# A change to a kernel

A Trainium2 kernel in raw Bass. Each change is traced through the code before it is run; then its result is given, and at the end why.

## The inputs

From the reference program:

~~~python
D_MODEL = 2048
BATCH = 1
SEQ = 512
DEPTH = 1
CHUNK = 64
Q_BLOCK = 128
N_MIXERS = 3
N_HEADS = 4
HEAD_DIM = 256
ATTN_WIDTH = N_HEADS * HEAD_DIM
DIFF_QK_DIM = HEAD_DIM // 2
D_FF = -(-8 * D_MODEL // (3 * 256)) * 256
RMS_EPS = 1e-6
DIFF_EPS = 1e-5
ALIBI_MAX_EXP = 8.0
HI = lax.Precision.HIGHEST
kernel_name = "chunk_causal_hybrid_fox_stickbreak_diffattn"
_drawn_inputs = setup_inputs
def setup_inputs(seed: int = 0) -> dict:
    key = jax.random.key(seed)
    keys = jax.random.split(key, 20)
    D, H, A = D_MODEL, N_HEADS, ATTN_WIDTH
    n_fox = len(range(0, DEPTH, N_MIXERS))
    n_sb = len(range(1, DEPTH, N_MIXERS))
    n_diff = len(range(2, DEPTH, N_MIXERS))
    def nrm(i, shape, scale):
        return jax.random.normal(keys[i], shape, jnp.float32) * scale
    return {
        "x": nrm(0, (BATCH, SEQ, D), 1.0),
        "norm_mix": 1.0 + nrm(1, (DEPTH, D), 0.02),
        "fox_w_in": nrm(2, (n_fox, D, 3 * A + H), D ** -0.5),
        "fox_b_f": 2.0 + nrm(3, (n_fox, H), 0.5),
        "fox_w_out": nrm(4, (n_fox, A, D), A ** -0.5),
        "sb_w_in": nrm(5, (n_sb, D, 3 * A), D ** -0.5),
        "sb_w_out": nrm(6, (n_sb, A, D), A ** -0.5),
        "diff_w_in": nrm(7, (n_diff, D, 3 * A), D ** -0.5),
        "diff_lambda_q1": nrm(8, (n_diff, DIFF_QK_DIM), 0.1),
        "diff_lambda_k1": nrm(9, (n_diff, DIFF_QK_DIM), 0.1),
        "diff_lambda_q2": nrm(10, (n_diff, DIFF_QK_DIM), 0.1),
        "diff_lambda_k2": nrm(11, (n_diff, DIFF_QK_DIM), 0.1),
        "diff_subln": 1.0 + nrm(12, (n_diff, HEAD_DIM), 0.02),
        "diff_w_out": nrm(13, (n_diff, A, D), A ** -0.5),
        "norm_ffn": 1.0 + nrm(14, (DEPTH, D), 0.02),
        "ffn_w_gate_up": nrm(15, (DEPTH, D, 2 * D_FF), D ** -0.5),
        "ffn_w_down": nrm(16, (DEPTH, D_FF, D), D_FF ** -0.5),
        "final_norm": 1.0 + nrm(17, (D,), 0.02),
    }
def setup_inputs(seed=0):
    import zlib
    import numpy as np
    out = dict(_drawn_inputs(seed))
    spreads = {}
    factors = {'norm_mix': 4.331, 'norm_ffn': 4.0, 'final_norm': 2.822}
    for name, (base, spread) in spreads.items():
        noise = np.random.default_rng([zlib.crc32(name.encode()), seed]).standard_normal(out[name].shape)
        drawn = base * np.exp(spread * noise) if base else spread * noise
        out[name] = __import__('jax').numpy.asarray(drawn.astype(out[name].dtype))
    for name, factor in factors.items():
        out[name] = (out[name] * factor).astype(out[name].dtype)
    return out
~~~

## The kernel

This version passes the check below. Parts that the changes do not touch are left out, as marked.

~~~python
from contextlib import ExitStack
import concourse.bass as bass
from concourse import mybir
F32 = mybir.dt.float32
F32R = mybir.dt.float32r
ALU = mybir.AluOpType
ACT = mybir.ActivationFunctionType
AX = mybir.AxisListType.X
P = 128
SLAB = 2048
RAW = 3
RING = 2
BANK = 512
RMS_EPS = 1e-6
FLT_MAX = 3.4028234e38
QK, VV = 4, 2
PER_HEAD = QK + VV
PASSES = ((0, 0), (0, 1), (1, 0))
class At:
    def __init__(self, off, per=0, i=0):
        assert per % (RAW * RING) == 0
        self.off, self.per, self.i = off, per, i
        self.raw, self.ring = off % RAW, off % RING
    def count(self, more=0):
        return self.per * self.i + (self.off + more)
    def landed(self):
        return (16 * (self.per // RAW)) * self.i + 16 * (self.off // RAW + 1)
    def plus(self, j):
        return At(self.off + j, self.per, self.i)
HALF = 256
QK8 = 8
PART = 1024
G0_PARTS, G_PARTS = 26, 36
G0_PRODUCTS, G_PRODUCTS = 22, 32
G0_HIGHS, G_HIGHS = 18, 28
def counted(first, per, r, more):
    return more if r is None else per * r + (first + more)
class Unit:
    def __init__(self, r, u):
        self.r, self.u = r, u
        self.nth = u - 2 if r is None else u
        self.first = 4 + 7 * self.nth if r is None else 7 * u
    def part(self, e):
        return counted(G0_PARTS, G_PARTS, self.r, self.first + e + 1)
# ... lines 45 to 51 stand in the diff
        return counted(4, 8, self.r, 2 * self.nth + j)
    def silu(self, j):
        return 2 + 2 * self.nth + j if self.r is None else 8 * self.r + (6 + 2 * self.nth + j)
    def act(self):
        return counted(4, 4, self.r, self.u + 1)
LOADS_0 = {("B11", 2): (0, 1), ("B12", 2): (1, 1), ("B22", 2): (4, 2), ("B21", 2): (5, 2),
           ("B11", 3): (2, 2), ("B12", 3): (3, 2), ("B22", 3): (4, 3), ("B21", 3): (5, 3),
           ("gate", 0): (2, 1), ("gate", 1): (3, 1), ("up", 0): (4, 1), ("up", 1): (5, 1),
           ("down", 0): (1, 2), ("down", 1): (0, 2), ("down", 2): (4, 4), ("down", 3): (3, 3),
           ("down", 4): (5, 4), ("down", 5): (2, 3), ("down", 6): (4, 5), ("down", 7): (3, 4)}
LOADS = {("B11", 0): (0, 1), ("B12", 0): (1, 1), ("B22", 0): (4, 1), ("B21", 0): (5, 1),
         ("B11", 1): (2, 1), ("B12", 1): (3, 1), ("B22", 1): (4, 2), ("B21", 1): (5, 2),
         ("B11", 2): (0, 2), ("B12", 2): (1, 2), ("B22", 2): (4, 3), ("B21", 2): (5, 3),
         ("B11", 3): (2, 2), ("B12", 3): (3, 2), ("B22", 3): (4, 4), ("B21", 3): (5, 4),
         ("down", 0): (1, 3), ("down", 1): (0, 3), ("down", 2): (4, 5), ("down", 3): (3, 3),
         ("down", 4): (5, 5), ("down", 5): (2, 3), ("down", 6): (4, 6), ("down", 7): (3, 4)}
SLOT_LOADS_0 = (2, 2, 3, 4, 5, 4)
SLOT_LOADS = (3, 3, 3, 4, 6, 5)
def fox_layer(nc, x, norm_mix, w_in, b_f, w_out, norm_ffn, w_gu, w_down, norm_out, out):
    _, S, D = x.shape
    H = b_f.shape[1]
    A = w_out.shape[1]
    HD = A // H
    F = w_down.shape[1]
    NT, ND = S // P, D // P
    NH = HD // P
    NK = A // P
    NC = D // BANK
    OWN = (3, 2)
    G = 4
    GROUPS = F // P // G
    FFN = 3 * G
    SCALE = HD ** -0.5
    FIRST_WO = PER_HEAD * H
    FIRST_FFN = FIRST_WO + 2 * NC
    SLABS = FIRST_FFN + FFN * GROUPS
    TRI = NT * (NT + 1) // 2 * P
    assert S == BANK and ND * P == SLAB and NC == NT == G == 4 and NH == 2 and GROUPS * G * P == F
# ... lines 90 to 100 left out
    with ExitStack() as ctx:
        def sb(name, shape, dt=F32):
            return ctx.enter_context(nc.sbuf_tensor(name, shape, dt))
        def sem(name):
            return ctx.enter_context(nc.semaphore(name))
# ... lines 106 to 109 left out
        hT = [sb(f"hT_{n}", [P, ND, S], F32R) for n in ("hi", "lo")]
        split = [sb(f"split_{n}", [P, RING, SLAB], F32R) for n in ("hi", "lo")]
        raw = sb("raw", [P, RAW, SLAB])
        oT = [sb(f"oT_{n}", [P, NK, S], F32R) for n in ("hi", "lo")]
        with ExitStack() as later:
            def over(name, cols, dt=F32):
                return later.enter_context(nc.sbuf_tensor(name, [P, cols], dt))
            xres_flat = over("xres", NT * D)
            s3 = [over(f"s3_{n}", 4 * S, F32R) for n in ("hi", "lo")]
            qq = over("qq", 2 * HALF)
            cc = over("cc", S)
            ga = over("ga", S)
        with ExitStack() as later:
            over("under_gain", NT * D)
            gain = over("gain", D)
        with ExitStack() as later:
            over("under_sy", NT * D + 3 * S)
            sy = over("sy", S)
            over("under_sz", 3 * S)
            sz = over("sz", S)
        xres = xres_flat[:].rearrange("p (t d) -> p t d", d=D)
        qk = [[sb(f"{w}T_{n}", [P, NH, S], F32R) for n in ("hi", "lo")] for w in "qk"]
        v = [sb(f"v_{n}", [P, NT, HD], F32R) for n in ("hi", "lo")]
        pT = [sb(f"pT_{n}", [P, TRI], F32R) for n in ("hi", "lo")]
        vT = sb("vT", [P, NH, S])
        decay_h = sb("decay_h", [P, S], F32R)
        tmp = sb("tmp", [P, 4, BANK])
        decay_t = sb("decay_t", [P, S], F32R)
        decay_s = sb("decay_s", [P, S], F32R)
        bound = sb("bound", [P, P])
        wf = sb("wf", [P, ND, H])
        rows = sb("rows", [P, H, 4])
        row_of = sb("row_of", [P, 8])
        head_of = sb("head_of", [P, H])
        bf_all = sb("bf_all", [P, H])
        bf = sb("bf", [P, 1])
        negmax = sb("negmax", [P, NT])
        rowsum = sb("rowsum", [P, NT])
        rinv = sb("rinv", [P, NT])
# ... lines 149 to 154 stand in the diff
        rstd = sb("rstd", [P, NT])
        warm = f32(decay_s[:])
        ps = ctx.enter_context(nc.psum_tensor("ps", [P, 8, BANK], F32))
        PROJ = (0, 1)
        PVB = (2, 3)
        GATE = PVB[0]
        SC = (4, 5, 6, 7)
        YB = ((0, 1, 7, 4), (2, 3, 5, 6))
        GU = ((2, 3), (0, 1))
        def flat(t):
            return t[:, :, :].rearrange("p a b -> p (a b)")
        h_ffn = [flat(t).rearrange("p (h k t) -> p h k t", k=ND, t=HALF) for t in hT]
        def quarter(part, h, second):
            return flat(hT[part])[:, (2 * h + second) * SLAB:(2 * h + second + 1) * SLAB]
        aT = [quarter(part, 1, 0).rearrange("p (f s) -> p f s", s=S) for part in range(2)]
        A11, A12, A22, S1, S2, S3, S4 = (
            [quarter(part, 0, 0) for part in range(2)], [quarter(part, 0, 1) for part in range(2)],
            [quarter(part, 1, 1) for part in range(2)],
            [flat(oT[part])[:, 0:SLAB] for part in range(2)], [flat(oT[part])[:, SLAB:2 * SLAB] for part in range(2)],
            [s3[part][:, :] for part in range(2)], [split[part][:, 1, :] for part in range(2)])
        A21 = [quarter(part, 1, 0) for part in range(2)]
        SEVEN = ((A11, 0), (S1, 1), (S2, 0), (S4, 2), (S3, 0), (A12, 3), (A22, 0))
        def bank_of(u, which):
            return (PROJ + PVB)[(u + which) % 4]
        def slot(n):
            return flat(raw)[:, n * PART:(n + 1) * PART]
        def ring(part, n):
            return split[part][:, 0, (n % 2) * PART:(n % 2 + 1) * PART]
        def parts(r, more):
            return counted(G0_PARTS, G_PARTS, r, more)
        def products_done(r, more):
            return counted(G0_PRODUCTS, G_PRODUCTS, r, more)
        def highs(r, more):
            return counted(G0_HIGHS, G_HIGHS, r, more)
        def y_before(r):
            return NT * NC if r is None else NT * NC * r + 2 * NT * NC
        def n_unit_parts(r):
            return G0_HIGHS if r is None else G_HIGHS
        def place(r, name, i):
            return (LOADS_0 if r is None else LOADS)[name, i]
        def wait_loaded(eng, r, name, i):
            n, nth_load = place(r, name, i)
            eng.wait_ge(part_in[n], 16 * nth_load if r is None else (16 * SLOT_LOADS[n]) * r
                        + 16 * (SLOT_LOADS_0[n] + nth_load))
        def units(r):
            return [Unit(r, u) for u in range(2 if r is None else 0, G)]
# ... lines 201 to 213 left out
        var_step = sem("var_step")
        rstd_ready = sem("rstd_ready")
        h_ready = sem("h_ready")
        scaled = sem("scaled")
        h_pool = sem("h_pool")
        weighted = sem("weighted")
        out_act = sem("out_act")
        out_dve = sem("out_dve")
        h_turned = sem("h_turned")
        hT_hi = sem("hT_hi")
        hT_done = sem("hT_done")
        pad_hi = sem("pad_hi")
        pad_lo = sem("pad_lo")
        warmed = sem("warmed")
        f_done = sem("f_done")
        gate_v = sem("gate_v")
        gate_s = sem("gate_s")
        qk_hi = sem("qk_hi")
        qk_done = sem("qk_done")
        v_taken = sem("v_taken")
        decay_ready = sem("decay_ready")
        s_done = sem("s_done")
        masked = sem("masked")
        max_ready = sem("max_ready")
        exp_done = sem("exp_done")
        inv_ready = sem("inv_ready")
        p_ready = sem("p_ready")
        vt_done = sem("vt_done")
        v_hi = sem("v_hi")
        v_ready = sem("v_ready")
        pt_done = sem("pt_done")
        pt_hi = sem("pt_hi")
        pt_ready = sem("pt_ready")
        pv_done = sem("pv_done")
# ... lines 248 to 253 stand in the diff
        product = sem("product")
        s_sum = sem("s_sum")
        s_hi = sem("s_hi")
        s_lo = sem("s_lo")
        q_copied = sem("q_copied")
        combined = sem("combined")
        y_done = sem("y_done")
        added = sem("added")
        silu_done = sem("silu_done")
        a_done = sem("a_done")
        a_hi = sem("a_hi")
        a_ready = sem("a_ready")
        block = ctx.enter_context(nc.Block())
        def tmp_row(tb):
            return tmp[:, :, :].rearrange("p a b -> p (a b)")[:, p_at[tb]:p_at[tb] + (tb + 1) * P]
        def pad(part):
            return oT[0][:, part * 4:(part + 1) * 4, :].rearrange("p a b -> p (a b)").rearrange(
                "p (k n) -> p k n", n=P)
        def own_chunks(norm, tb, q):
            return NT * sum(OWN[:norm]) + OWN[norm] * tb + q + 1
        def shared_chunks(norm, tb, q):
            return NT * (norm * NC - sum(OWN[:norm])) + (NC - OWN[norm]) * tb + q - OWN[norm] + 1
        def wait_normalised(eng, norm, tb, q):
            if q < OWN[norm]:
                eng.wait_ge(h_ready, own_chunks(norm, tb, q))
            else:
                eng.wait_ge(h_pool, shared_chunks(norm, tb, q))
        DOWN = [(cb, tb) for cb in range(NC) for tb in range(NT)]
        LAST_DOWN = DOWN[:NT * (NC - 2)] + [(2, 0), (2, 1), (3, 0), (3, 1), (2, 2), (3, 2), (2, 3), (3, 3)]
        def nth(cb, tb, last=True):
            return (LAST_DOWN if last else DOWN).index((cb, tb)) + 1
        def down_bank(cb, tb, last):
            return (PROJ + PVB)[tb] if last and cb == NC - 1 else SC[tb]
        def finish_before(cb, tb, finish):
# ... lines 288 to 292 left out
        def squared(cb, tb):
            return NT + NT * NC + nth(cb, tb)
# ... lines 295 to 325 left out
        def _(sp):
            def load(at, view, source, first=False):
                if not first:
                    sp.wait_ge(lo_ready, at.count(1 - RAW))
                sp.dma_start(view, source).then_inc(raw_in[at.raw], 16)
# ... lines 331 to 339 left out
            for tb in range(NT):
                sp.dma_start(xres[:, tb, :], x_v[:, tb, :]).then_inc(x_in[tb], 16)
                if tb == 0:
                    sp.dma_start(gain[:], norm_mix.rearrange("a d -> (a d)").partition_broadcast(P)
                                 ).then_inc(gain_in, 16)
                if tb == 1:
                    with nc.allow_non_contiguous_dma(reason="the gate's four columns"):
                        sp.dma_start(wf[:], w_in_v[:, :, 3 * A:3 * A + H]).then_inc(wf_in, 16)
            sp.dma_start(bf_all[:], b_f.rearrange("a h -> (a h)").partition_broadcast(P)).then_inc(bf_in, 16)
            load_head(0)
            with sp.Fori(1, H) as h:
# ... lines 351 to 357 left out
            def load_part(r, name, i):
                n, _ = place(r, name, i)
                if name == "down":
                    cb, second = divmod(i, 2)
                    k = 2 * second if r is None else G * r + (G + 2 * second)
                    source = w_down_v[:, bass.ds(k, 2), cb * BANK:(cb + 1) * BANK]
                    view = slot(n).rearrange("p (k n) -> p k n", n=BANK)
                else:
                    if r is None and name in ("gate", "up"):
                        up, second, u = name == "up", i, 1
                    else:
                        up, second, u = name in ("B12", "B22"), name in ("B21", "B22"), i
                    col = u * P + up * F if r is None else (G * P) * r + (G * P + u * P + up * F)
                    source = w_gu_v[:, QK8 * second:QK8 * second + QK8, bass.ds(col, P)]
                    view = slot(n).rearrange("p (k n) -> p k n", n=P)
                sp.dma_start(view, source).then_inc(part_in[n], 16)
            def load_units(r):
                every = units(r)
                if r is None:
                    sp.wait_ge(lo_ready, FIRST_FFN)
                    load_part(r, "gate", 0)
                    load_part(r, "gate", 1)
                    sp.wait_ge(lo_ready, FIRST_FFN + 1)
                    load_part(r, "up", 0)
                    load_part(r, "up", 1)
                    sp.wait_ge(lo_ready, FIRST_FFN + 2)
                    load_part(r, "B11", 2)
                    load_part(r, "B12", 2)
                    for n, (name, u) in enumerate((("B11", 3), ("B12", 3), ("B22", 2), ("B21", 2))):
                        sp.wait_ge(t_lo, n + 1)
                        load_part(r, name, u)
                else:
                    for n, name, u in ((1, "B12", 0), (2, "B11", 0), (5, "B21", 0), (6, "B11", 1), (7, "B22", 0),
                                       (8, "B12", 1)):
                        sp.wait_ge(t_lo, parts(r, n - 8))
# ... lines 393 to 404 stand in the diff
                        load_part(r, *(("down", 1) if end else ("B11", u + 2)))
            def is_last(r):
                return isinstance(r, int) and r == GROUPS - 2
# ... lines 408 to 418 stand in the diff
                for i in (6, 7):
                    sp.wait_ge(t_lo, parts(r, n_unit_parts(r) + i - 3))
                    load_part(r, "down", i)
            def load_last(cb):
                n = LAST_RAW[cb]
                sp.dma_start(raw[:, n, :].rearrange("p (k n) -> p k n", n=BANK),
                             w_down_v[:, (GROUPS - 1) * G:GROUPS * G, cb * BANK:(cb + 1) * BANK]
                             ).then_inc(raw_in[n], 16)
            load_group(None)
            with sp.Fori(0, GROUPS - 2) as r:
                load_group(r)
# ... lines 430 to 436 stand in the diff
            sp.wait_ge(lo_ready, LAST + 1)
            load_last(3)
            for tb in range(NT):
                for q, ready, count in ((1, out_act, 1), (3, out_dve, 1), (0, out_dve, 2), (2, out_act, 2)):
                    sp.wait_ge(ready, 2 * tb + count)
                    sp.dma_start(out_v[:, tb, q * BANK:(q + 1) * BANK], y(tb, q)).then_inc(out_done, 16)
            sp.wait_ge(out_done, 16 * NT * NC)
        @block.gpsimd
        def _(pool):
            nc.gpsimd.memset(warm, 0.0).then_inc(const_set, 1)
            nc.gpsimd.memset(half[:], -0.5).then_inc(const_set, 1)
            nc.gpsimd.memset(ident[:], 0.0).then_inc(const_set, 1)
            nc.gpsimd.memset(bound[:], FLT_MAX).then_inc(const_set, 1)
            nc.gpsimd.memset(rows[:], 0.0).then_inc(const_set, 1)
            pool.wait_ge(const_set, 5)
            nc.gpsimd.affine_select(out=ident[:], in_=ident[:], compare_op=ALU.not_equal, fill=1.0, base=0,
                                    pattern=[[-1, P]], channel_multiplier=1).then_inc(const_set, 1)
            for part in range(2):
                nc.gpsimd.memset(oT[0][:, part * 4:(part + 1) * 4, :].bitcast(F32), 0.0).then_inc(const_set, 1)
            nc.gpsimd.affine_select(out=bound[:], in_=bound[:], compare_op=ALU.is_ge, fill=-FLT_MAX, base=0,
                                    pattern=[[-1, P]], channel_multiplier=1).then_inc(const_set, 1)
            nc.gpsimd.affine_select(out=rows[:], in_=rows[:], compare_op=ALU.not_equal, fill=1.0, base=0,
                                    pattern=[[-32, H], [-1, 4]], channel_multiplier=1).then_inc(const_set, 1)
            steps = 0
            def step(ins):
                nonlocal steps
                steps += 1
                ins.then_inc(var_step, 1)
                pool.wait_ge(var_step, steps)
            for norm in range(2):
                for tb in range(NT):
                    v1 = var[:, tb:tb + 1]
                    if norm == 0:
                        pool.wait_ge(sq_done, tb + 1)
                        total = sumsq[:, tb, 0:1]
                    else:
                        pool.wait_ge(sq_done, NT + NT * NC * norm - NT + tb + 1)
                        step(nc.gpsimd.tensor_tensor(out=pairs[:], in0=sumsq[:, tb, 0:2], in1=sumsq[:, tb, 2:4],
                                                     op=ALU.add))
                        step(nc.gpsimd.tensor_tensor(out=v1, in0=pairs[:, 0:1], in1=pairs[:, 1:2], op=ALU.add))
                        total = v1
                    step(nc.gpsimd.tensor_scalar(v1, total, 1.0 / D, RMS_EPS, ALU.mult, ALU.add))
                    nc.gpsimd.tensor_tensor(out=rstd[:, tb:tb + 1], in0=v1, in1=half[:],
                                            op=ALU.pow).then_inc(rstd_ready, 1)
                    if tb == 0:
                        pool.wait_ge(gain_in, 16 * (norm + 1))
                    for q in range(OWN[norm], NC):
                        pool.wait_ge(scaled, shared_chunks(norm, tb, q))
# ... lines 485 to 490 stand in the diff
                pool.wait_ge(sq_done, squared(cb, tb))
                if cb < NC - 1:
                    nc.gpsimd.tensor_tensor(out=y(tb, cb), in0=y(tb, cb), in1=gain_out[:, cb * BANK:(cb + 1) * BANK],
                                            op=ALU.mult).then_inc(weighted, 1)
                if cb == NC - 2:
                    step(nc.gpsimd.tensor_tensor(out=v1, in0=sumsq[:, tb, 0:1], in1=sumsq[:, tb, 1:2], op=ALU.add))
                    step(nc.gpsimd.tensor_tensor(out=v1, in0=v1, in1=sumsq[:, tb, 2:3], op=ALU.add))
                    step(nc.gpsimd.tensor_scalar(v1, v1, 1.0 / D, RMS_EPS, ALU.mult, ALU.add))
                if cb == NC - 1:
                    step(nc.gpsimd.tensor_scalar(v1, sumsq[:, tb, 3:4], 1.0 / D, v1, ALU.mult, ALU.add))
                    nc.gpsimd.tensor_tensor(out=rstd[:, tb:tb + 1], in0=v1, in1=half[:],
                                            op=ALU.pow).then_inc(rstd_ready, 1)
        CONSTS = 10
        @block.scalar
        def _(act):
            def split_hi(at, first=False):
                act.wait_ge(raw_in[at.raw], at.landed())
                if not first:
                    wait_used(act, at.plus(-RING))
                nc.scalar.activation(split[0][:, at.ring, :], raw[:, at.raw, :], ACT.Copy).then_inc(hi_ready, 1)
            def take_hT(norm, tb, chunks=range(NC)):
                for q in chunks:
                    act.wait_ge(h_turned, 4 * NT * norm + 4 * tb + q + 1)
                    nc.scalar.activation(turned_to(0, norm, tb, q),
                                         ps[:, turned(norm, tb, q)[0], :].rearrange("p (c t) -> p c t", t=P),
                                         ACT.Copy).then_inc(hT_hi, 1)
            def scale(norm, tb):
                act.wait_ge(rstd_ready, NT * norm + tb + 1)
                for q in range(OWN[norm], NC):
                    if tb:
                        act.wait_ge(h_turned, 4 * NT * norm + 4 * tb + q - 3)
                    nc.scalar.activation(tmp[:, q, :], y(tb, q), ACT.Copy,
                                         scale=rstd[:, tb:tb + 1]).then_inc(scaled, 1)
            def softmax(h):
# ... lines 525 to 548 left out
            def head(at, h, before=None):
                fresh = before is None
# ... lines 551 to 605 left out
            with act.Fori(1, H) as h:
# ... lines 607 to 614 left out
            act.wait_ge(pt_ready, PT_BANKS * H)
            for cb in range(NC):
                act.dma_start(xres[:, :, cb * BANK:(cb + 1) * BANK],
                              x_v[:, :, cb * BANK:(cb + 1) * BANK]).then_inc(x_in[cb], 16)
            act.dma_start(gain[:], norm_ffn.rearrange("a d -> (a d)").partition_broadcast(P)).then_inc(gain_in, 16)
            def square(count, cb, tb, scratch):
                act.wait_ge(added, count)
                nc.scalar.activation(scratch, y(tb, cb),
                                     ACT.Square, accum_out=sumsq[:, tb, cb:cb + 1]).then_inc(sq_done, 1)
            split_hi(wo.plus(2))
            for cb in range(NC - 1):
                for tb in range(NT):
                    square(NT * cb + tb + 1, cb, tb, ps[:, YB[cb % 2][tb], :])
                split_hi(wo.plus(2 * cb + 3))
                if cb < NC - 2:
                    split_hi(wo.plus(2 * cb + 4))
            last = NC - 1
            for tb in range(NT):
                if tb == NT - 1:
                    split_hi(wo.plus(2 * NC))
                square(NT * last + tb + 1, last, tb, ps[:, YB[last % 2][tb], :])
                if tb == NT - 1:
                    split_hi(wo.plus(2 * NC + 1))
                    scale(1, tb)
                if tb:
                    take_hT(1, tb - 1)
                if tb < NT - 1:
                    scale(1, tb)
            take_hT(1, NT - 1)
            def finish(tb):
                act.wait_ge(rstd_ready, NT * 2 + tb + 1)
                for cb in (1, 2):
                    act.wait_ge(weighted, weighed(cb, tb))
                    nc.scalar.activation(y(tb, cb), y(tb, cb), ACT.Copy,
                                         scale=rstd[:, tb:tb + 1]).then_inc(out_act, 1)
            def part_hi(r, n, source):
                if n >= 2:
                    if n - 2 < n_unit_parts(r):
                        act.wait_ge(highs_read, highs(r, n - 1))
                    elif n % 2 == 0:
                        act.wait_ge(product, products_done(r, n_unit_parts(r) + (n - n_unit_parts(r)) // 2))
                    else:
                        act.wait_ge(y_done, y_before(r) + NT * ((n - n_unit_parts(r)) // 2))
                elif r is None:
                    wait_used(act, At(FIRST_FFN))
                elif n == 0:
                    act.wait_ge(product, products_done(r, 0))
                else:
                    act.wait_ge(y_done, y_before(r))
                nc.scalar.activation(ring(0, n), source, ACT.Copy).then_inc(t_hi, 1)
            def plain_hi(r, n, name, i):
# ... lines 666 to 672 stand in the diff
            def copy_q(at, j):
                act.wait_ge(product, at.product(j))
                act.wait_ge(combined, at.combined(0))
                nc.scalar.activation(qq[:, j * HALF:(j + 1) * HALF], ps[:, bank_of(at.u, j), 0:HALF],
                                     ACT.Copy).then_inc(q_copied, 1)
            def gate_one(at):
                act.wait_ge(combined, at.combined(4))
                nc.scalar.activation(ga[:, 0:HALF], ga[:, 0:HALF], ACT.Silu).then_inc(silu_done, 1)
            def gate_two(at):
                act.wait_ge(product, at.product(6))
                nc.scalar.activation(ga[:, HALF:S], ps[:, bank_of(at.u, 0), 0:HALF], ACT.Silu).then_inc(silu_done, 1)
            def act_hi(r, f, source):
                act.wait_ge(a_done, counted(4, 4, r, f + 1))
                nc.scalar.activation(aT[0][:, f, :], source, ACT.Copy).then_inc(a_hi, 1)
            def unit(at, before, then):
                if before:
                    gate_two(before)
                sum_hi(at, 2)
                copy_q(at, 0)
                if before:
                    act_hi(at.r, before.u, ga[:, :])
                plain_hi(at.r, at.first + 3, "B22", at.u)
                copy_q(at, 1)
                sum_hi(at, 4)
                plain_hi(at.r, at.first + 5, "B21", at.u)
                sum_hi(at, 6)
                if then:
                    plain_hi(at.r, then.first, "B11", then.u)
                elif is_last(at.r):
                    last_hi(0)
                else:
                    down_hi(at.r, 0)
                gate_one(at)
                if then:
# ... lines 707 to 709 left out
            def is_last(r):
                return isinstance(r, int) and r == GROUPS - 2
            def all_units(r):
                every = units(r)
                for at, before, then in zip(every, [None] + every[:-1], every[1:] + [None]):
                    unit(at, before, then)
            def group(r, following):
                all_units(r)
                at = units(r)[-1]
# ... lines 719 to 722 left out
                plain_hi(following, 0, "B11", 0)
                sum_hi(Unit(following, 0), 1)
            def last_hi(cb):
                act.wait_ge(raw_in[LAST_RAW[cb]], LAST_LANDED[cb])
                at = units(GROUPS - 2)[-1]
# ... lines 728 to 760 left out
            plain_hi(None, 4, "B11", 2)
# ... lines 762 to 769 left out
            with act.Fori(0, GROUPS - 2) as r:
                group(r, r + 1)
            all_units(GROUPS - 2)
            at = units(GROUPS - 2)[-1]
# ... lines 774 to 777 left out
            for cb, tb in LAST_DOWN:
# ... lines 779 to 782 left out
                square(NT * NC * GROUPS + nth(cb, tb), cb, tb, tmp[:, tb, :])
                finish_before(cb, tb, finish)
        @block.vector
        def _(dve):
# ... lines 787 to 844 left out
            def head(at, h, head_col, before=None):
                fresh = before is None
# ... lines 847 to 884 left out
            nc.vector.tensor_tensor(row_of[:, 4:5], row_of[:, 0:1], row_of[:, 1:2], ALU.add).then_inc(stat, 1)
            nc.vector.tensor_tensor(row_of[:, 5:6], row_of[:, 2:3], row_of[:, 3:4], ALU.add).then_inc(stat, 1)
# ... lines 887 to 893 left out
            nc.vector.tensor_scalar(z, ps[:, GATE, :], bf[:, 0:1], None, ALU.add).then_inc(gate_v, 1)
# ... lines 895 to 899 left out
            nc.vector.tensor_tensor_scan(cum, z, logs, 0.0, ALU.mult, ALU.add).then_inc(gate_v, 1)
# ... lines 901 to 905 left out
            nc.vector.tensor_scalar(mixed, f32(decay_h[:]), row_of[:, 0:1], row_of[:, 5:6], ALU.mult,
                                    ALU.add).then_inc(gate_v, 1)
            nc.vector.tensor_scalar(z, f32(decay_h[:]), row_of[:, 6:7], row_of[:, 4:5], ALU.mult,
                                    ALU.add).then_inc(gate_v, 1)
            dve.wait_ge(gate_v, 8)
            nc.vector.scalar_tensor_tensor(decay_t[:], logs, row_of[:, 1:2], mixed, ALU.mult,
                                           ALU.add).then_inc(gate_v, 1)
            nc.vector.scalar_tensor_tensor(decay_s[:], logs, row_of[:, 7:8], z, ALU.mult,
                                           ALU.add).then_inc(gate_v, 1)
            dve.wait_ge(gate_v, 10)
            head(At(0, PER_HEAD, 0), 0, head_of[:, 0:1])
            with dve.Fori(1, H) as h:
# ... lines 918 to 924 left out
            def add(count, cb, bank, tb):
                dve.wait_ge(y_done, count)
                part = y(tb, cb)
                nc.vector.tensor_tensor(part, ps[:, bank, :], part, ALU.add).then_inc(added, 1)
            split_lo(wo.plus(2))
            for cb in range(NC - 1):
                dve.wait_ge(x_in[cb], 32)
                for tb in range(NT):
                    add(NT * cb + tb + 1, cb, YB[cb % 2][tb], tb)
# ... lines 934 to 938 left out
            for tb in range(NT):
                if tb == NT - 1:
                    split_lo(wo.plus(2 * NC))
                add(NT * cb + tb + 1, cb, YB[cb % 2][tb], tb)
# ... lines 943 to 959 left out
            def part_lo(r, n, source):
                dve.wait_ge(t_hi, parts(r, n + 1))
# ... lines 962 to 968 left out
                elif r is None:
# ... lines 970 to 974 left out
                nc.vector.tensor_tensor(ring(1, n), source, f32(ring(0, n)), ALU.subtract).then_inc(t_lo, 1)
            def named_lo(r, n, name, i):
                part_lo(r, n, slot(place(r, name, i)[0]))
            def unit_lo(at, e):
                named_lo(at.r, at.first + e, ("B11", "B11", "B11", "B22", "B12", "B21", "B11")[e], at.u)
            def down_lo(r, i):
                named_lo(r, n_unit_parts(r) + i, "down", i)
            def sum_of(at, into, other):
                x1, x2 = (slot(place(at.r, name, at.u)[0]) for name in (into, other))
                nc.vector.tensor_tensor(x1, x1, x2, ALU.add).then_inc(t_sum, 1)
            def first_sum(at):
                dve.wait_ge(t_lo, at.part(0))
                wait_loaded(dve, at.r, "B12", at.u)
                sum_of(at, "B11", "B12")
            def second_sum(at):
                dve.wait_ge(t_lo, at.part(1))
                wait_loaded(dve, at.r, "B22", at.u)
                sum_of(at, "B11", "B22")
            def combine(at, out, j, in0, in1, op):
                nc.vector.tensor_tensor(out, in0, in1, op).then_inc(combined, 1)
            def bank(at, which):
                return ps[:, bank_of(at.u, which), 0:HALF]
            def act_out(r, f, count):
                dve.wait_ge(silu_done, count)
                nc.vector.tensor_tensor(ga[:], ga[:], cc[:], ALU.mult).then_inc(a_done, 1)
            def act_lo(r, f, source):
                dve.wait_ge(a_hi, counted(4, 4, r, f + 1))
                nc.vector.tensor_tensor(aT[1][:, f, :], source, f32(aT[0][:, f, :]),
                                        ALU.subtract).then_inc(a_ready, 1)
            def unit(at, before, then):
                unit_lo(at, 1)
                second_sum(at)
                if before:
                    act_out(at.r, before.u, before.silu(2))
                unit_lo(at, 2)
                if before:
                    act_lo(at.r, before.u, ga[:])
                elif at.r is None:
                    act_lo(None, 0, ga[:])
# ... lines 1014 to 1021 stand in the diff
                nc.vector.tensor_tensor(cc[:, 0:HALF], qq[:, HALF:2 * HALF], bank(at, 0),
                                        ALU.subtract).then_inc(combined, 1)
                unit_lo(at, 4)
                dve.wait_ge(product, at.product(3))
# ... lines 1026 to 1033 stand in the diff
                unit_lo(at, 6)
                dve.wait_ge(product, at.product(5))
                dve.wait_ge(a_ready, counted(4, 4, at.r, at.u))
                nc.vector.tensor_tensor(ga[:, 0:HALF], bank(at, 3), qq[:, 0:HALF], ALU.add).then_inc(combined, 1)
                if then:
                    unit_lo(then, 0)
                    first_sum(then)
                elif is_last(at.r):
                    last_lo(0)
                else:
                    down_lo(at.r, 0)
            def is_last(r):
                return isinstance(r, int) and r == GROUPS - 2
            def all_units(r):
                every = units(r)
                for at, before, then in zip(every, [None] + every[:-1], every[1:] + [None]):
                    unit(at, before, then)
            def group(r, following):
                all_units(r)
                at = units(r)[-1]
                down_lo(r, 1)
                act_out(r, at.u, at.silu(2))
                act_lo(r, at.u, ga[:])
                for cb in range(NC):
                    if cb < NC - 1:
                        down_lo(r, 2 * cb + 2)
                    else:
                        unit_lo(Unit(following, 0), 0)
                        first_sum(Unit(following, 0))
                    for tb in range(NT):
                        add(y_before(r) + nth(cb, tb, last=False), cb, SC[tb], tb)
                    if cb < NC - 1:
                        down_lo(r, 2 * cb + 3)
            def last_lo(cb):
                dve.wait_ge(hi_ready, LAST + cb + 1)
# ... lines 1069 to 1075 left out
            def sum_piece(i):
# ... lines 1077 to 1079 left out
                step(sy[:], f32(A22[0][:, c]), f32(A22[1][:, c]), ALU.add)
# ... lines 1081 to 1083 left out
                step(qq[:], f32(A21[0][:, c]), f32(A21[1][:, c]), ALU.add)
                dve.wait_ge(s_sum, 6 * i + 2)
                step(sy[:], qq[:], sy[:], ALU.subtract)
                step(sz[:], f32(A11[0][:, c]), f32(A11[1][:, c]), ALU.add)
# ... lines 1088 to 1096 left out
            def fourth_piece(i):
                c = slice(i * S, (i + 1) * S)
                dve.wait_ge(s_lo, 12 + i)
                step(qq[:], f32(A12[0][:, c]), f32(A12[1][:, c]), ALU.add)
                dve.wait_ge(s_sum, 24 + 3 * i + 1)
                step(qq[:], qq[:], f32(S2[0][:, c]), ALU.add)
                dve.wait_ge(s_sum, 24 + 3 * i + 2)
                step(qq[:], qq[:], f32(S2[1][:, c]), ALU.add)
# ... lines 1105 to 1127 left out
            with dve.Fori(0, GROUPS - 2) as r:
                group(r, r + 1)
            all_units(GROUPS - 2)
            at = units(GROUPS - 2)[-1]
# ... lines 1132 to 1134 left out
            for cb, tb in LAST_DOWN:
                add(y_before(at.r) + nth(cb, tb), cb, down_bank(cb, tb, True), tb)
# ... lines 1137 to 1140 left out
        def _(pe):
            def products(bank, stationary, moving, tiles, first=True, last=True):
                for t in tiles:
                    for sp, mp in PASSES:
                        ins = nc.tensor.matmul(bank, stationary(sp, t), moving(mp, t),
                                               start=first and t == tiles[0] and (sp, mp) == PASSES[0],
                                               stop=last and t == tiles[-1] and (sp, mp) == PASSES[-1])
# ... lines 1148 to 1204 left out
            def head(at, h, before=None):
                fresh = before is None
# ... lines 1207 to 1250 left out
            with pe.Fori(1, H) as h:
# ... lines 1252 to 1276 left out
            def half(cb, part, tb):
# ... lines 1278 to 1285 left out
            for cb in range(1, NC - 1):
                for part in range(2):
                    for tb in range(NT):
                        half(cb, part, tb)
            for tb, part in ((0, 0), (1, 0), (0, 1), (1, 1), (2, 0), (2, 1), (3, 0), (3, 1)):
                if part == 1 and tb == 2:
                    turn(1, 0)
                half(NC - 1, part, tb)
# ... lines 1294 to 1301 left out
            def plain_part(n, bank, second):
# ... lines 1303 to 1309 left out
                pe.wait_ge(t_lo, n + 1)
# ... lines 1311 to 1314 left out
            def half_product(at, e):
# ... lines 1316 to 1327 left out
                pe.wait_ge(t_lo, at.part(e))
# ... lines 1329 to 1333 left out
            def unit(at):
                first = at.r is None and at.nth == 0
# ... lines 1336 to 1363 left out
            def bank_free(r, cb, tb, last=False):
                before = nth(cb - 1, tb, last) if cb else nth(NC - 1, tb, last=False) - NT * NC
# ... lines 1366 to 1371 left out
            def group(r):
                for at in units(r):
                    unit(at)
                for cb in range(NC):
                    for second in range(2):
                        pe.wait_ge(t_lo, parts(r, n_unit_parts(r) + 2 * cb + second + 1))
                        if cb == 0:
                            pe.wait_ge(a_ready, counted(4, 4, r, 2 * second + 2))
# ... lines 1380 to 1399 left out
            with pe.Fori(0, GROUPS - 2) as r:
                group(r)
            r = GROUPS - 2
            for at in units(r):
# ... lines 1404 to 1409 left out
            pe.wait_ge(a_ready, counted(4, 4, r, G - 1))
# ... lines 1411 to 1414 left out
            pe.wait_ge(a_ready, counted(4, 4, r, G))
# ... lines 1416 to 1439 left out
~~~

## The check

Each version is built for the chip and then run in the instruction-level simulator with its race detector on. The run must end, and the outputs must be finite and agree with the reference within bounds. A version can fail by a data race, a semaphore race, a deadlock, NaN or inf, wrong values, a read of memory that it has not written, or a refusal by the build. The simulator fills memory that was never written with NaN and refuses most reads of bytes that still belong to an earlier tile. The race detector takes semaphore waits and drains, with what follows from them, as order. Queue order serves between TensorE's matmuls and transposes, except in the row-tile case below; on another engine it does not order a compute instruction's write after an earlier compute instruction's read, whatever the distance. It also counts as data races, when nothing orders them, two engines on one PSUM bank and 32-partition quadrant, reads included; two matmuls from different row tiles of one tiling mode into one bank and quadrant; and two Pool instructions in which different Q7 cores both read or both write the same 16 partitions, the cores being counted from each operand's start partition. A wait on an engine's compute instruction covers its earlier compute instructions. Most reads of SBUF or PSUM bytes last written under another tensor's name are refused, padding included.

## Change 1, to the kernel above

~~~diff
--- before.py
+++ after.py
@@ -45,7 +45,9 @@
     def product(self, e):
         return counted(G0_PRODUCTS, G_PRODUCTS, self.r, self.first + e + 1)
     def sums(self, j):
-        return counted(8, 16, self.r, 4 * self.nth + j)
+        return counted(4, 8, self.r, 2 * self.nth + j)
+    def summed(self):
+        return 16 * (self.nth + 1) if self.r is None else 64 * self.r + 16 * (2 + self.nth + 1)
     def combined(self, j):
         return counted(8, 16, self.r, 4 * self.nth + j)
     def copied(self, j):
@@ -149,6 +151,7 @@
         sb("mixer_rest", [P, 248])
         ident = sb("ident", [P, P])
         half = sb("half", [P, 1])
+        turn_of = sb("turn_of", [P, 1])
         sumsq = sb("sumsq", [P, NT, NC])
         pairs = sb("pairs", [P, 2])
         var = sb("var", [P, NT])
@@ -248,6 +251,8 @@
         o_hi = sem("o_hi")
         o_ready = sem("o_ready")
         t_sum = sem("t_sum")
+        sum_in = [sem(f"sum{j}_in") for j in (3, 4)]
+        turns = sem("turns")
         t_hi = sem("t_hi")
         t_lo = sem("t_lo")
         highs_read = sem("highs_read")
@@ -393,12 +398,12 @@
                         load_part(r, name, u)
                 for at in every[:-1]:
                     u, end = at.u, at.u == G - 2
-                    sp.wait_ge(t_sum, at.sums(3))
+                    sp.wait_ge(t_lo, at.part(4))
                     load_part(r, "B22", u + 1)
                     if not (end and is_last(r)):
                         sp.wait_ge(t_lo, at.part(4))
                         load_part(r, *(("down", 0) if end else ("B12", u + 2)))
-                    sp.wait_ge(t_sum, at.sums(4))
+                    sp.wait_ge(t_lo, at.part(6))
                     load_part(r, "B21", u + 1)
                     sp.wait_ge(t_lo, at.part(6))
                     if not (end and is_last(r)):
@@ -408,11 +413,11 @@
             def load_group(r):
                 load_units(r)
                 at = units(r)[-1]
-                sp.wait_ge(t_sum, at.sums(3))
+                sp.wait_ge(t_lo, at.part(4))
                 load_part(r, "down", 2)
                 sp.wait_ge(t_lo, at.part(4))
                 load_part(r, "down", 3)
-                sp.wait_ge(t_sum, at.sums(4))
+                sp.wait_ge(t_lo, at.part(6))
                 load_part(r, "down", 4)
                 sp.wait_ge(t_lo, at.part(6))
                 load_part(r, "down", 5)
@@ -430,7 +435,7 @@
             load_units(GROUPS - 2)
             load_last(0)
             at = units(GROUPS - 2)[-1]
-            sp.wait_ge(t_sum, at.sums(4))
+            sp.wait_ge(t_lo, at.part(6))
             load_last(1)
             sp.wait_ge(t_lo, at.part(6))
             load_last(2)
@@ -485,6 +490,25 @@
                         nc.gpsimd.tensor_tensor(out=tmp[:, q, :], in0=tmp[:, q, :],
                                                 in1=gain[:, q * BANK:(q + 1) * BANK],
                                                 op=ALU.mult).then_inc(h_pool, 1)
+            def add_part(at, j, into, other):
+                x1, x2 = (slot(place(at.r, name, at.u)[0]) for name in (into, other))
+                if at.r is not None or at.nth or j:
+                    pool.wait_ge(turns, counted(4, 8, at.r, 2 * at.nth + j))
+                nc.gpsimd.tensor_tensor(out=turn_of[:], in0=half[:], in1=half[:], op=ALU.add).then_inc(turns, 1)
+                pool.dma_start(x1, x2, accum_op=ALU.add).then_inc(sum_in[j], 16)
+            def unit_sums(at):
+                pool.wait_ge(t_sum, at.sums(2))
+                add_part(at, 0, "B12", "B22")
+                pool.wait_ge(t_lo, at.part(2))
+                wait_loaded(pool, at.r, "B21", at.u)
+                add_part(at, 1, "B11", "B21")
+            for at in units(None):
+                unit_sums(at)
+            with pool.Fori(0, GROUPS - 2) as r:
+                for at in units(r):
+                    unit_sums(at)
+            for at in units(GROUPS - 2):
+                unit_sums(at)
             pool.wait_ge(gain_in, 16 * 3)
             for cb, tb in LAST_DOWN:
                 v1 = var[:, tb:tb + 1]
@@ -666,7 +690,11 @@
                 wait_loaded(act, r, name, i)
                 part_hi(r, n, slot(place(r, name, i)[0]))
             def sum_hi(at, e):
-                act.wait_ge(t_sum, at.sums((0, 1, 2, 0, 3, 0, 4)[e]))
+                if e < 4:
+                    act.wait_ge(t_sum, at.sums(e))
+                else:
+                    act.wait_ge(sum_in[e // 2 - 2], at.summed())
+                    act.wait_ge(t_lo, at.part(e - 2))
                 part_hi(at.r, at.first + e, slot(place(at.r, "B12" if e == 4 else "B11", at.u)[0]))
             def down_hi(r, i):
                 plain_hi(r, n_unit_parts(r) + i, "down", i)
@@ -1014,8 +1042,6 @@
                     act_lo(None, 1, cc[:])
                     dve.wait_ge(a_ready, 2)
                 unit_lo(at, 3)
-                dve.wait_ge(t_sum, at.sums(2))
-                sum_of(at, "B12", "B22")
                 dve.wait_ge(q_copied, at.copied(2))
                 dve.wait_ge(product, at.product(2))
                 dve.wait_ge(a_done, counted(4, 4, at.r, at.u))
@@ -1026,8 +1052,6 @@
                 dve.wait_ge(combined, at.combined(1))
                 nc.vector.tensor_tensor(cc[:, 0:HALF], bank(at, 2), cc[:, 0:HALF], ALU.add).then_inc(combined, 1)
                 unit_lo(at, 5)
-                dve.wait_ge(t_lo, at.part(2))
-                sum_of(at, "B11", "B21")
                 dve.wait_ge(product, at.product(4))
                 nc.vector.tensor_tensor(cc[:, HALF:S], qq[:, HALF:2 * HALF], bank(at, 0),
                                         ALU.subtract).then_inc(combined, 1)
~~~

### Trace

1. The diff in order.
- `sums` goes to 2 per unit, and `summed()` is new.
- `turn_of` [P,1] is new in SBUF; `sum_in[0..1]` and `turns` are new semaphores.
- SP: the waits on `sums(3)` and `sums(4)` become `t_lo` `part(4)` and `part(6)`, in `load_units`, `load_group` and the last group.
- Pool: `add_part` and `unit_sums` issue accumulating DMAs on `raw` slots.
- ACT: `sum_hi` for e = 4 and 6 waits on `sum_in` and `t_lo`.
- DVE: the third and fourth `sum_of` go, with their waits on `t_sum` `sums(2)` and `t_lo` `part(2)`.

2. Counts. `t_sum` now gets 2 per unit. Group None has units 2 and 3, so 4 in all, and a loop group has 8: `counted(4, 8, r, 2*nth+j)` fits. `sum_in[j]` gets 16 per unit: None gives 16, 32; r = 0 gives 48, 64, 80, 96; r = 1 starts at 64+48 = 112. `turns` gets 1 per add: None waits none, 1, 2, 3; r = 0, unit 0 waits 4 and 5; r = 1 starts at 12. These are exactly the preceding increments, so writes of `turn_of` follow one another. The counts agree.

3. New operands. `turn_of` is written by Pool from `half`, which Pool set at the start under `const_set` ≥ 5, and nothing reads it. It costs a few bytes on an allocation whose left-out lines prevent a full total. The DMA has float32 on both sides, [128, 1024], and is issued from Pool; the Trainium skill's DMA page ties per-element accumulation to that software path. Legal as printed.

4. Are the bytes of the third sum safe? Pool waits on `t_sum` `sums(2)`. That is after `second_sum`, and DVE's earlier `first_sum`, which read B12, is covered. Those two sums waited for B12 and B22 to load. ACT and DVE read B22 for part 3 meanwhile, read beside read. ACT takes B12 only after `sum_in[0]` reaches its full 16 for this unit. Closed.

5. And the fourth sum? It updates B11 after `t_lo` `part(2)`; that low half was computed after the matching `t_hi`, so both readers of the old B11 are finished. `wait_loaded(pool, at.r, "B21", at.u)` covers the source. ACT reads the result after `sum_in[1]`. The same DMA page warns that an accumulate holds nothing between its read and its write, but the two sums touch different slots, so no write intervenes.

6. Can SP reload a slot too soon? B22 is refilled after `t_lo` `part(4)`: the low half of part 4 follows ACT's high half, which follows `sum_in[0]`. B21 is refilled after `part(6)`, which follows `sum_in[1]`. No part up to 6 of unit u needs B22 or B21 of unit u+1, so the later waits make no cycle. Closed.

7. Can the next unit's increment meet this unit's wait on `sum_in`? Pool's next third sum needs `second_sum` of the next unit. DVE gets there after `unit_lo(at, 4)` and `unit_lo(at, 6)`, whose `t_hi` waits follow ACT's waits on `sum_in`. The next increment is ordered after the wait.

8. What else did the removed DVE sums order? A wait on an engine's compute instruction covers its earlier compute instructions. Formerly `sum_of(at, "B12", "B22")` stood after `unit_lo(at, 3)`, so ACT's wait on `sums(3)` in `sum_hi(at, 4)` also told ACT that DVE had finished the low half of part 3. Likewise `sums(4)`, after `unit_lo(at, 5)`, covered part 5.

9. Does ACT need that? `ring(0, n)` has two places, by `n % 2`. `part_lo` reads `f32(ring(0, n))`, and ACT's `part_hi` for n+2 overwrites the same place. With unit 0 of a loop group, first = 0: part 3 lies in place 1, and so does part 5. ACT runs `sum_hi(at, 4)`, then `plain_hi(at.r, at.first + 5, "B21", at.u)`.

10. The waits in front of that write, now: `wait_loaded`, then `part_hi`'s `act.wait_ge(highs_read, highs(r, n - 1))`, here 4 reads of a group's highs, parts 0 to 3. Before it, `sum_hi(at, 4)` waits on `sum_in[0]` and on `at.part(2)`, the third low half. `sum_in[0]` carries only Pool's wait on `sums(2)`, which DVE reaches before the low halves of parts 2 and 3. `copy_q` waits on `product(1)` and `combined(0)`, earlier still. None names `t_lo` of part 3.

11. Could `highs_read` carry it? It is incremented by TensorE in lines left out, and the printed middle of `half_product` has `pe.wait_ge(t_lo, at.part(e))` between two left-out pieces. A semaphore named for reads of the highs, separate from `product`, fits the two passes on the high half placed before that wait, which would then carry only part 2's low half. The added `act.wait_ge(t_lo, at.part(e - 2))` points the same way: for e = 4 it supplies precisely the low half of part 2, which would be needless if `highs_read` implied it. The exact increment line is not shown.

12. On that reading, DVE's read of place 1 for part 3 and ACT's write of place 1 for part 5 are unordered. The next place repeats it: part 7, `plain_hi(at.r, then.first, "B11", then.u)`, overwrites part 5's place, while `sum_hi(at, 6)` gives only `part(4)`. Parts 4 and 6 are covered by the new wait. Part 3 is covered through `sums(2)`, which follows `unit_lo(at, 1)`. So only the plain parts after the moved sums lose their order, in group None already.

13. Weighing. Sums, counts, reloads and semaphores close. The lost order on `split_hi`'s ring, DVE reading part 3 against ACT writing part 5, stands in every unit. In time DVE may usually be ahead, so values could survive, but a detector that off TensorE takes only waits and drains, with what follows from them, as order should report it. The forecast is a data race, with the left-out `highs_read` line as the remaining doubt.

Verdict before the run: it fails with a data race (chance of passing: 17 in 100).

### Result

The version failed with a data race.

~~~text
RaceCondition: Single-core race (core 0)
WRITE(split_hi) without proper synchronization with prior op READ(split_hi) which is DVE instruction #301, but this WRITE is only synchronized with DVE instructions through #298.
Prior Instruction I-2407 : DVE TensorTensor wait:S[product]>=6 out=[dt.float32r@split_lo_set+1024:[[4096, 128], [1, 1024]]] in=[dt.float32@raw_set+4096:[[6144, 128], [1, 1024]], dt.float32@split_hi_set+1024:[[4096, 128], [1, 1024]]] op=AluOpType.subtract  update:S[t_lo]++1
Current Instruction I-1178 : ACT Activation wait:S[highs_read]>=8 out=[dt.float32r@split_hi_set+1024:[[4096, 128], [1, 1024]]] in=[dt.float32@raw_set+5120:[[6144, 128], [1, 1024]], 0, 1, 0] func=ActivationFunctionType.Copy  update:S[t_hi]++1
~~~

## Trying a fix

Step 12 found this fault: unit 2 of group None, `first` 4, with I-2407 as part 7 from B22 (+4096) and I-1178 as part 9 from B21 (+5120), `highs_read` ≥ 8. `sum_hi` must supply `part(3)` and `part(5)`; its one shared wait mends both places.

~~~diff
--- before.py
+++ after.py
@@ -695,5 +695,5 @@
                 else:
                     act.wait_ge(sum_in[e // 2 - 2], at.summed())
-                    act.wait_ge(t_lo, at.part(e - 2))
+                    act.wait_ge(t_lo, at.part(e - 1))
                 part_hi(at.r, at.first + e, slot(place(at.r, "B12" if e == 4 else "B11", at.u)[0]))
             def down_hi(r, i):
~~~

For e = 4 the wait now covers the low half of part 3, for e = 6 that of part 5, so the following writes of place 1 are ordered; `part(2)` and `part(4)` stay covered. DVE reaches both lows without ACT's pending part, as the old `sums(3)` and `sums(4)` required, so no cycle appears. Counts and space stay unchanged. What remains is a fault hidden behind this one, in the accumulating DMAs or in left-out lines. Chance of passing: 82 in 100.

The patched version passed the check.

The run confirms that the one changed line gives the order the check asked for; the patched version was not run on a chip. The patch cures the fault and keeps both moved sums. It gives up an overlap: ACT's high half of part 4 now waits for the low half of part 3, though its own place needs only `part(2)`. In the forecast, "the following writes of place 1" fails for odd `first`: in unit 3 of group None, `first` 11, they fall in place 0.

## Why change 1 failed

The check's rule decides: semaphore waits and what follows from them are order, and a wait on an engine's compute instruction covers its earlier compute instructions. Before the change, ACT's waits on `sums(3)` and `sums(4)` gave that cover, because each DVE sum stood after the low half concerned.

A chip can be harmed: the Trainium skill's architecture page says that unsynchronised concurrent access to one memory is a real hazard. A late DVE would subtract part 5's high half from part 3's source.

The trace in hindsight. Steps 8 to 10 decided it and hold: the removed sums' covering effect, then the missing wait in front of part 5. Step 11 rested on left-out TensorE lines and on a guess from the name `highs_read`; the result settles that this wait does not order the read of part 3. Step 12's second place, part 7 over part 5, is not named by the message and was not run alone; in the patched version the wait on `part(5)` stands before it. The counts in step 2 recount correctly.

To carry over. When work moves off an engine, list which of that engine's earlier reads and writes its semaphore used to cover. Then check that every later access that conflicts with one of them, here each overwrite of a place in the two-place ring, is still ordered after it, by a wait or an explicit drain, or by what follows from other waits and drains.
